# A change to a kernel

A Trainium2 kernel in raw Bass. Each change is traced through the code before it is run; then its result is given, and at the end why.

## The inputs

From the reference program:

~~~python
D_MODEL = 2048
BATCH = 1
SEQ = 256
DEPTH = 2
CHUNK = 64
MIX_A = D_MODEL
MIX_B = D_MODEL
MIX = MIX_A + MIX_B
H_A = 8
DV_A = MIX_A // H_A
DK_A = DV_A // 2
QK_A = H_A * DK_A
H_B = 8
DB = MIX_B // H_B
CONV_W = 4
LRU_C = 8.0
EPS = 1e-6
SEG_SIZES = [2 * QK_A, MIX_A, MIX_A, MIX_A, H_A, H_A, MIX_B, MIX_B]
SPLIT_AT = [int(s) for s in np.cumsum(SEG_SIZES)[:-1]]
N_IN = int(sum(SEG_SIZES))
DEPTH_2 = 4
N_MIXERS = 3
HEAD_DIM = 128
MIX_WIDTH = (3 * D_MODEL) // 4
MIX_HEADS = MIX_WIDTH // HEAD_DIM
MEM_WIDTH = D_MODEL // 4
MEM_HEADS = MEM_WIDTH // HEAD_DIM
BRANCH_WIDTH = MIX_WIDTH + MEM_WIDTH
N_MEM = 256
GMLP_GROUP = 128
Q_BLOCK = 128
DIFF_HEAD_DIM = HEAD_DIM // 2
REL_BUCKETS = 32
REL_MAX_DIST = 128
NEG = -1e30
A_IN = 2 * MIX_WIDTH + MEM_WIDTH + BRANCH_WIDTH
B_IN = 3 * MIX_WIDTH + MIX_HEADS + MEM_WIDTH + BRANCH_WIDTH
C_IN = 3 * MIX_WIDTH + MEM_WIDTH + BRANCH_WIDTH
N_A = (DEPTH_2 + 2) // 3
N_B = (DEPTH_2 + 1) // 3
N_C = DEPTH_2 // 3
def setup_inputs(seed=0):
    out = dict(first_inputs(seed))
    for name, value in second_inputs(seed + 1).items():
        if name != "x":
            out[name + "_2"] = value
    return out
def setup_inputs(seed=0):
    import zlib
    import numpy as np
    out = dict(_drawn_inputs(seed))
    spreads = {}
    factors = {'i_bias': 8.0,
     'head_norm_g': 4.263,
     'b_a': 8.0,
     'b_x': 8.0,
     'mem_norm_g_2': 8.0,
     'mem_q_norm_g_2': 8.0,
     'mem_k_norm_g_2': 8.0,
     'a_ln_g_2': 5.253,
     'a_ln_b_2': 8.0,
     'b_q_norm_g_2': 8.0,
     'b_k_norm_g_2': 8.0,
     'c_q_norm_g_2': 8.0,
     'c_k_norm_g_2': 7.994,
     'c_subln_g_2': 8.0}
    for name, (base, spread) in spreads.items():
        noise = np.random.default_rng([zlib.crc32(name.encode()), seed]).standard_normal(out[name].shape)
        drawn = base * np.exp(spread * noise) if base else spread * noise
        out[name] = __import__('jax').numpy.asarray(drawn.astype(out[name].dtype))
    for name, factor in factors.items():
        out[name] = (out[name] * factor).astype(out[name].dtype)
    return out
~~~

## The kernel

This version passes the check below. Parts that the changes do not touch are left out, as marked.

~~~python
from contextlib import ExitStack
import concourse.bass as bass
import numpy as np
from concourse import mybir
F32 = mybir.dt.float32
F32R = mybir.dt.float32r
ALU = mybir.AluOpType
ACT = mybir.ActivationFunctionType
AX = mybir.AxisListType
P = 128
D = 2048
S = 256
KT = D // P
CH = 512
NB = 8
KB = KT // NB
RING = 4
LEAD = 3
FIRST = 2
MEM_AT = (0, 2, 4, 6)
TBC = 16
EPS = 1e-6
HA = 8
DV = 256
COL_QK, COL_V, COL_O, COL_ZA = 0, 2048, 4096, 6144
COL_G = 8192
COL_XB = 8208
COL_ZB = 10256
MIXW = 1536
MH = 12
NG, HG, QC, LB, LW, BA, BX, LM = 0, 16, 32, 96, 112, 176, 192, 208
NPAR = 224
NG2, FGN, MQ, MK_, BQ, BK, CQ, CK, CS = 0, 64, 80, 84, 88, 89, 90, 91, 92
NPAR2 = 93
C_ID, C_TRI, C_CAUSAL, C_BLK, C_BMUL, C_ONE = 0, 128, 384, 768, 1152, 1280
N_CONST = C_ONE + 1
def bucket_onehot():
    oh = np.zeros((32, 384), np.float32)
    first = BUCKET_FIRST
    for r in range(383):
        rel = r - 255
        n = abs(rel)
        b = n if n < 8 else 8 + sum(n >= f for f in first)
        oh[(16 if rel > 0 else 0) + b, r] = 1.0
    return oh
BUCKET_FIRST = (12, 16, 23, 32, 46, 64, 91)
# ... lines 47 to 54 left out
    for base, m in ((C_CAUSAL, causal), (C_BLK, block)):
# ... lines 56 to 68 left out
        self.src, self.ready, self.dst, self.kt0, self.gain, self.store = src, ready, dst, kt0, gain, store
        self.rs, self.sub, self.taps, self.bias, self.to = rs, sub, taps, bias, to
        self.two, self.cols, self.weights = two, cols, weights
        self.hn, self.g, self.xt, self.chunk, self.at, self.pt, self.ms = hn, g, xt, chunk, at, pt, ms
        self.mode, self.bank, self.gives = mode, bank, gives
        self.times = times
        self.form, self.par, self.emptied, self.order = form, par, emptied, order
BANKS = {
# ... lines 77 to 83 left out
EMPTIED = {"hn": "hn_out", "vt": "vt_out", "cq": "cq_x", "cx": "cx_x", "mv": "mv_out", "to": "to_out",
           "gt": "gt_out", "zb": "zb_out", "ge": "ge_x", "ox": "ox_out"}
TIMES = {"tp_pe": 2, "tp_hi": 2, "tp_lo": 2, "ge_o": 2, "ge_x": 2, "ge_y": 2, "ge_t": 2}
class Plan:
    def __init__(self):
        self.slots = []
        self.at = {}
        self.chunks = 0
        self.blocks = 0
        self.emptier = [None, None]
    def here(self):
        return len(self.slots)
    def piece(self, slot, kind, **kw):
        p = Piece(kind, **kw)
        self.at.setdefault(slot, []).append(p)
        return p
    def empty(self, n):
        self.slots += [None] * n
    def chunk(self, weights, form, src, kind, need=None, order=None, **kw):
        par = self.chunks % 2
        c = Piece("chunk", weights=weights, form=form, src=src, par=par, emptied=self.emptier[par],
                  order=order or range(NB))
        self.chunks += 1
        for i in range(NB):
            self.slots.append((c, i, self.blocks, (need or {}).get(i)))
            self.blocks += 1
        c.done = self.blocks
        e = self.piece(self.here(), kind, chunk=c, **kw)
        self.emptier[par] = (EMPTIED[kind], e)
        return e
    def pair(self, a, b, ends, need=None):
        cs = []
        for weights, form, src, kind, kw in (a, b):
# ... lines 117 to 135 left out
        count, last, holder, used = {}, {}, {}, {}
# ... lines 137 to 153 left out
def make_plan():
    pl = Plan()
    def tp(slot, src, ready, dst, kt0, gain):
        return pl.piece(slot, "tp", src=src, ready=ready, dst=dst, kt0=kt0, gain=gain)
    def tiles(pieces, signal="tp_lo", where=(0, 2, 4, 6)):
        if signal == "tp_lo":
            return {i + h: (signal, p, h) for i, p in zip(where, pieces) for h in range(2)}
        return {i: (signal, p) for i, p in zip(where, pieces)}
    def gate_rows(slot, two):
        pl.piece(slot, "gates_row", two=two)
        for r in range(2):
            pl.piece(slot + 1 + r, "gates_ser", two=two, r=r)
        pl.piece(slot + 3, "gates_sum", two=two)
        if two:
            pl.piece(slot + 4, "gates_exp")
# ... lines 169 to 196 left out
    for l in range(2):
        base = pl.here()
        pl.piece(base + 1, "rs", dst="x")
        pl.piece(base + 4, "rx")
        for j in range(4):
            pl.chunk(("w_in", l, COL_QK + CH * j, 0), "feat", "u", "cq", need=tiles(xt) if j == 0 else None)
            for r in range(2):
                pl.piece(pl.here() + 1 + r, "conv", to="cq", r=r, l=l, taps=QC + 4 * j)
            pl.piece(pl.here() + 3, "cqs", j=j)
        pl.piece(base + 33, "gates_w", cols=16, weights=("w_in", l, COL_G))
        g = pl.piece(base + 36, "gates_mm", xt=xt[3])
        pl.piece(base + 39, "gates_in", g=g, l=l, two=True)
        gate_rows(base + 40, True)
        pl.piece(base + 50, "gates_col", g=g)
        ya, lr = [], []
        for p in range(4):
            pl.chunk(("w_in", l, COL_V + CH * p, 0), "tok", "u", "mv")
            pl.chunk(("w_in", l, COL_O + CH * p, 0), "tok", "u", "to")
            pl.chunk(("w_in", l, COL_ZA + CH * p, 0), "tok", "u", "gt")
            s = pl.here()
            for hh in range(2):
                ms = pl.piece(s + 1 + 2 * hh, "ms", l=l, h=2 * p + hh)
                pl.piece(s + 2 + 2 * hh, "mo", ms=ms, l=l, h=2 * p + hh, hh=hh)
            mf = pl.piece(s + 5, "mf", l=l, p=p)
            ya.append(tp(s + 8, "o", ("mf_out", mf), "y", 4 * p, ("par", l * NPAR + HG + 4 * p, 1)))
        def lru_in(p):
# ... lines 223 to 235 left out
        def lru_gate(p):
            pl.chunk(("w_in", l, COL_ZB + CH * p, 0), "feat", "u", "zb")
            pl.piece(pl.here() + 4, "lrz", l=l, p=p)
            lr.append(pl.piece(pl.here() + 5, "lry", l=l, p=p))
        pl.piece(pl.here() + 5, "load_wax", l=l, p=0)
        lru_in(0)
        for j in range(4):
            pl.chunk(("w_out", l, CH * j, 0), "tok", "y", "ox", j=j, store=False,
                     need=tiles(ya) if j == 0 else None)
        for p in range(4):
# ... lines 246 to 266 left out
    for i in range(4):
# ... lines 268 to 271 left out
        base = pl.here()
        pl.piece(base + 1, "load_kv", i=i)
        need = tiles(xt)
        def gate(grp):
            pl.chunk(w_in + (col_g + CH * grp, 0), "tok", "u", "gt")
        def queries(col, sub, gain, dst, need=None):
            hn = pl.chunk(w_in + (col, 0), "tok", "u", "hn", need=need, rs="x", sub=sub)
            pl.piece(pl.here() + 3, "qt", hn=hn, gain=gain, dst=dst, store=None)
        def attention(mode, grp, slot):
            late = mode == "C"
            for j in range(4):
# ... lines 283 to 297 left out
        if kind == "A":
            pl.piece(base + 3, "wst_in", a=i // 3)
            pl.piece(base + 20, "wst", a=i // 3, r=0)
            pl.piece(base + 21, "wst", a=i // 3, r=1)
            for j in range(3):
                pl.chunk(w_in + (MIXW + CH * j, 0), "tok", "u", "ge", to=("vg", j), need=need)
                pl.piece(pl.here() + 1, "lst", a=i // 3, j=j)
                need = None
            pl.piece(base + 3 + 4 * (i == 0), "rs", dst="x", times="f" if i == 0 else None)
            for j in range(3):
                pl.piece(pl.here() + 2 + j, "ln", a=i // 3, j=j)
# ... lines 309 to 316 left out
                ts.append(tp(pl.here() + 4, "o", ("sv_out", sv), "y", 4 * grp, None))
        else:
            queries(col_mq, 4, ("par2", MQ + i, "mem"), "qt", need=need)
            pl.piece(base + 3, "rs", dst="x")
            gate(3)
            tm = attention("mem", 3, pl.here() - NB + 4)
            if kind == "B":
                pl.piece(base + 5, "rx")
                pl.piece(base + 6, "gates_w", cols=MH, weights=("b_w_in_2", 0, 3 * MIXW))
                g = pl.piece(base + 9, "gates_mm", xt=xt[3])
                pl.piece(base + 12, "gates_in", g=g, l=2, two=False)
                gate_rows(base + 13, False)
            ts = []
            sub, gq, gk = (4, BQ, BK) if kind == "B" else (8, CQ, CK)
            for grp in range(3):
                queries(CH * grp, sub, ("par2", gq, kind), "qt")
                queries(MIXW + CH * grp, sub, ("par2", gk), "kt")
                pl.chunk(w_in + (2 * MIXW + CH * grp, 0), "tok", "u", "vt", rs="x", store=None)
                h = pl.here()
                gate(grp)
                ts.append(attention(kind, grp, h - 3 if kind == "B" else h - 4))
        need = tiles([ts[0], ts[1], tm, ts[2]])
        order = [0, 1, 2, 3, 6, 7, 4, 5]
        xt = []
        oxs = pl.pair(*((("w_out_2", i, CH * j, 0), "tok", "y", "ox", dict(j=j, store=i == 3, order=order))
# ... lines 342 to 352 left out
def log1p_poly(x, s, s2, acc, step, parts=(0, 1, 2)):
    def run(v):
        if 0 in parts:
            step(v.tensor_scalar(s, x, 2.0, None, ALU.add))
            step(v.reciprocal(s, s))
            step(v.tensor_tensor(s, s, x, ALU.mult))
            step(v.tensor_tensor(s2, s, s, ALU.mult))
            step(v.tensor_scalar(acc, s2, 1.0 / 19, None, ALU.mult))
        for part, ks in ((1, (17, 15, 13, 11)), (2, (9, 7, 5, 3))):
            for k in ks if part in parts else ():
                step(v.scalar_tensor_tensor(out=acc, in0=acc, scalar=1.0 / k, in1=s2, op0=ALU.add, op1=ALU.mult))
        if 2 not in parts:
            return
        step(v.scalar_tensor_tensor(out=acc, in0=acc, scalar=1.0, in1=s, op0=ALU.add, op1=ALU.mult))
        step(v.tensor_scalar(acc, acc, 2.0, None, ALU.mult))
    return run
def program(nc, A, out):
    pl = make_plan()
    V, SC_E, T, G = nc.vector, nc.scalar, nc.tensor, nc.gpsimd
    with ExitStack() as ctx:
        def sb(name, shape, dt=F32):
            return ctx.enter_context(nc.sbuf_tensor(name, shape, dt))
        def bank(name, n):
            return ctx.enter_context(nc.psum_tensor(name, [P, n, 512], F32))
        sems = {}
        def sem(name):
            if name not in sems:
                sems[name] = ctx.enter_context(nc.semaphore(name))
            return sems[name]
        RAW = sb("weights_raw", [P, RING, KB, CH])
        WH = sb("weights_hi", [P, RING, KB, CH], F32R)
        WL = sb("weights_lo", [P, RING, KB, CH], F32R)
        ACTS = {"u": (sb("u_hi", [P, KT, S], F32R), sb("u_lo", [P, KT, S], F32R)),
                "y": (sb("y_hi", [P, KT, S], F32R), sb("y_lo", [P, KT, S], F32R))}
        X = sb("x_rows", [P, 2, D])
        CST = sb("constants_sb", [P, N_CONST])
        PAR = sb("params_one", [P, 2 * NPAR])
        PAR2 = sb("params_two", [P, NPAR2])
        PARQ = sb("query_gains", [P, NPAR2])
        SM = sb("smalls", [P, 256])
        QKB = sb("qk_tiles", [P, 4096])
        W = sb("work", [P, 13824])
        ACC = bank("acc", 4)
        TR = bank("tr", 2)
        SCB = bank("sc", 1)
        NMB = bank("nm", 1)
        kvd = nc.dram_tensor("kv_scratch", [4, 2, P, 1024], F32).ap()
        tbd = nc.dram_tensor("bias_scratch", [MH, TBC, 384], F32).ap()
        def view(t, at, *dims):
            n = int(np.prod(dims))
            v = t[:, at:at + n]
            if len(dims) == 2:
                v = v.rearrange("p (a b) -> p a b", b=dims[1])
            if len(dims) == 3:
                v = v.rearrange("p (a b c) -> p a b c", b=dims[1], c=dims[2])
            return v
        ID = CST[:, C_ID:C_ID + P]
        ONE = CST[:, C_ONE:C_ONE + 1].to_broadcast([P, P])
        TZ = view(W, 0, 2, 512)
        SZ = view(W, 1024, 2, 512)
        O = view(W, 2048, 2, 512)
        JK = view(W, 3072, 512)
        VB4 = view(W, 3584, 2, 2, 257)
        TO = view(W, 4612, 2, 512)
        E = view(W, 5636, 384)
        PTM = view(W, 6020, 384)
        XP = view(W, 6404, 4, 259)
        CV = view(W, 7440, 4, 256)
        ZB = view(W, 8464, 4, 256)
        TRB = view(W, 9488, 4, 256)
        TIB = view(W, 10512, 4, 256)
        SQB = view(W, 11536, 4, 256)
        ZT = view(W, 12560, 4, 256)
        ROWS_L = view(W, 10512, 7, 256)
        WGR_L = view(W, 8464, KT, 16)
        QT = view(W, 3584, 4, 256)
        KTB = view(W, 4608, 4, 256)
        VB = view(W, 5632, 2, 512)
        WGR_B = view(W, 5632, KT, 16)
        WGH = ACTS["y"][0][:, 0:8].rearrange("p k (a b) -> p (k a) b", b=P)
        WGL = ACTS["y"][1][:, 0:8].rearrange("p k (a b) -> p (k a) b", b=P)
        SQ = view(W, 6656, 2, 512)
        NBUF = view(W, 7680, 2, 512)
        LBM = [view(W, 8704, 384), view(W, 12560, 384)]
        PB = [view(W, 9216, 512), view(W, 9728, 512)]
        PTB = view(W, 10240, 512)
        BT = [view(W, 10752, 256), view(W, 11008, 256)]
        BM = [view(W, 11264, 384), view(W, 11776, 384)]
        ROWS_B = view(W, 11776, 7, 256)
        TBV = view(W, 12560, 384)
        TBL = view(W, 12160, MH)
        OH = view(W, 12944, 384)
        LNG = view(W, 3584, MIXW)
        LNB = view(W, 5120, MIXW)
        UG = view(W, 4608, 2, 512)
        WS = view(W, 7680, MH, P)
        GX = [view(W, 9728, 512), TZ[:, 0]]
        GT = [view(W, 3072, 512), TZ[:, 1]]
        VG = view(W, 10752, 2, MIXW)
        WAX = view(QKB, 2048, 2, 4, 256)
        FG = view(QKB, 0, D)
        MK = view(QKB, 2048, 4, 256)
        MV = view(QKB, 3072, 2, 512)
        WT = view(QKB, 0, MH, P)
        BSR = view(QKB, 1536, P)
        BST = view(QKB, 1664, MH)
        DG = view(W, 5636, 2, P)
        DG_B = view(W, 9216, 2, P)
        RB = sb("rms_rows", [P, S])
        MGT = sb("mem_gains", [P, 16])
        MGR = view(W, 640, P)
        DECAY = sb("lru_decay", [P, 2, 16])
        at = [0]
        def small(n):
            at[0] += n
            return SM[:, at[0] - n:at[0]]
        SSQ = small(8)
        MS = small(2)
        RSTD = {"x": small(2), "m": small(2), "f": small(2)}
        HALF = {"x": small(2), "m": small(2), "f": small(2)}
        SS = small(16)
        PWH = small(16)
        TW = small(16)
        DEN = small(4)
        R4 = small(4)
        R2 = small(4)
        ST_FLAT = small(36)
        ST = ST_FLAT[:, 0:24].rearrange("p (a b) -> p a b", b=6)
        MVS = small(8).rearrange("p (a b) -> p a b", b=2)
        VV = small(4)
        PW4 = small(4)
        SC4 = small(4)
        GC = small(32)
        NMX = small(4)
        SMX = small(4)
        RR = small(4)
        NLAM = small(1)
        LAMS = small(2)
        MH_ = small(16)
        GB = small(6)
        def wait(eng, name, p):
            if isinstance(p, Piece):
                p = (p.n + 1) * TIMES.get(name, 1)
            if p:
                eng.wait_ge(sem(name), p)
        def ref(eng, r):
            if r is not None and len(r) == 3:
                half(eng, r[0], r[1], r[2])
            elif r is not None:
                wait(eng, r[0], r[1])
        def half(eng, name, p, h):
            eng.wait_ge(sem(name), 2 * p.n + h + 1)
        block = ctx.enter_context(nc.Block())
        def gate_cols(w, raw, cols):
            if cols == MH:
                return w[:, :, 0:MH], raw[:, :, 0:MH]
            return (w[:, :, 0:64].rearrange("p k (g c) -> p k g c", c=32)[:, :, :, 0:HA],
                    raw.rearrange("p k (g c) -> p k g c", c=HA))
        def w_rows(weights, row0, rows, cols):
            name, l, col = weights
            return A[name][l][row0:row0 + rows, col:col + cols]
        def done(p):
            return p.chunk.done
        def param(gain, k):
            if gain[0] == "mg":
                return MGT[:, gain[1] + k:gain[1] + k + 1]
            if gain[0] == "par":
                return PAR[:, gain[1] + k:gain[1] + k + 1]
            c = gain[1] + (k if gain[2] == 1 else 0)
            return PAR2[:, c:c + 1]
        def acc(p):
            return ACC[:, 2 * p.chunk.par:2 * p.chunk.par + 2, :]
        @block.sync
        def _(sp):
            sp.dma_start(CST[:, C_ID:C_ID + P], A["consts"][:, C_ID:C_ID + P]).then_inc(sem("id_in"), 16)
            mem = A["mem_2"][0].rearrange("(t p) d -> p t d", p=P)
            for n in range(pl.here()):
                slot = pl.slots[n]
                if slot:
                    c, i, b, _ = slot
                    if b in MEM_AT:
                        j = MEM_AT.index(b)
                        cs = slice(CH * j, CH * j + CH)
                        sp.dma_start(X[:, :, cs], mem[:, :, cs]).then_inc(sem("x_in%d" % j), 16)
                    if b >= RING:
                        sp.wait_ge(sem("lo_done"), b - RING + 1)
                    name, l, col, row = c.weights
                    src = w_rows((name, l, col), row + c.order[i] * KB * P, KB * P, CH)
                    sp.dma_start(RAW[:, b % RING], src.rearrange("(t p) n -> p t n", p=P)).then_inc(
                        sem("loaded%d" % (b % RING)), 16)
        @block.gpsimd
        def _(pool):
            G.memset(MH_, -0.5).then_inc(sem("pool_const"), 1)
            pool.wait_ge(sem("x_in1"), 16)
            PR = view(W, 0, 5, P)
# ... lines 548 to 567 left out
            for c, name in ((0, "i_bias"), (2, "f_bias")):
                pool.dma_start(GB[0:HA, c:c + 2], A[name].rearrange("l h -> h l"),
                               allow_slow_non_contiguous=True).then_inc(sem("par_in"), 16)
            pool.dma_start(GB[0:MH, 4:5], A["b_b_f_2"].rearrange("l h -> h l"),
                           allow_slow_non_contiguous=True).then_inc(sem("par_in"), 16)
            LAMB = view(W, 1024, 256)
            pool.dma_start(LAMB, bass.AP(tensor=A["c_lam_2"].tensor, offset=0, ap=[[0, P], [1, 256]])
# ... lines 575 to 580 left out
            def bias_in(h):
                for a in range(P // TBC):
                    pool.dma_start(BT[h % 2][TBC * a:TBC * a + TBC],
                                   bass.AP(tensor=tbd.tensor, offset=h * TBC * 384 + P - 1 - TBC * a,
                                           ap=[[383, TBC], [1, 256]])).then_inc(sem("bt_in%d" % (h % 2)), 16)
            def power(src, dst, ready, p, gives, extra=None):
                wait(pool, ready, p)
                G.tensor_tensor(dst, src, MH_[:, 0:src.shape[1]], ALU.pow).then_inc(sem(gives), 1)
            for n in range(pl.here()):
                for p in pl.at[n]:
# ... lines 591 to 645 left out
                    elif k == "wst_in":
                        wait(pool, "ox_out", p.last.get("ox"))
                        pool.dma_start(WS, A["a_w_s_2"][p.a].rearrange("h t s -> t h s")).then_inc(sem("ws_in"), 16)
                        wait(pool, "fn_out", 4)
                        pool.dma_start(BSR[0:MH], A["a_b_s_2"][p.a]).then_inc(sem("ws_in"), 16)
                    elif k == "cb":
                        pool.wait_ge(sem("tb_st"), 16)
# ... lines 653 to 655 left out
                        if p.n + 1 < MH:
                            if p.n:
                                pool.wait_ge(sem("cb_out"), p.n)
                            bias_in(p.n + 1)
                        wait(pool, "lg_l", p.last.get("lg"))
                        pool.wait_ge(sem("bt_in%d" % (p.n % 2)), 16 * (P // TBC) * (p.n // 2 + 1))
                        b, bm = BT[p.n % 2], BM[p.n % 2]
                        G.tensor_tensor(bm[:, 0:128], b[:, 128:256], CST[:, C_BLK:C_BLK + 128], ALU.add)
                        G.tensor_tensor(bm[:, 128:384], b, CST[:, C_BLK + 128:C_BLK + 384], ALU.add).then_inc(sem("cb_out"), 1)
        def stored(p):
            n_ = 0
            for q in ("qt", "vt"):
                r = p.last.get(q)
                while r is not None:
                    n_ += bool(r.store)
                    r = r.last.get(q)
            return n_
        @block.scalar
        def _(act):
            def split(b):
                act.wait_ge(sem("loaded%d" % (b % RING)), 16 * (b // RING + 1))
                if b >= RING:
                    act.wait_ge(sem("mm_done"), b - RING + 1)
                SC_E.activation(WH[:, b % RING], RAW[:, b % RING], ACT.Copy).then_inc(sem("hi_done"), 1)
            steps = [0]
            def step(ins):
                steps[0] += 1
                ins.then_inc(sem("act_step"), 1)
                act.wait_ge(sem("act_step"), steps[0])
            def tanh(dst, src, **kw):
                return SC_E.activation(dst, src, ACT.Tanh, **kw)
            act.dma_start(MGR[0:16], A["mem_norm_g_2"].rearrange("(k p) -> k p", p=P)).then_inc(sem("mg_in"), 16)
            for n in range(pl.here()):
# ... lines 689 to 696 left out
                for p in pl.at[n]:
# ... lines 698 to 766 left out
                    elif k == "tbias":
                        act.wait_ge(sem("tb_pe"), 1)
                        SC_E.activation(TBV[0:MH], NMB[0:MH, 0, 0:384], ACT.Copy).then_inc(sem("tb_out"), 1)
                    elif k == "cqs":
                        wait(act, "cq_c", p)
# ... lines 772 to 779 left out
                    elif k == "gates_row":
                        R = ROWS_L if p.two else ROWS_B
                        h = HA if p.two else MH
                        wait(act, "gl_a", p)
                        SC_E.activation(R[0:h, 2], R[0:h, 2], ACT.Exp, scale=-1.0).then_inc(sem("gl_e"), 1)
                    elif k == "gates_exp":
                        wait(act, "gl_b", last["gates_sum"])
                        SC_E.activation(ROWS_L[0:HA, 4], ROWS_L[0:HA, 4], ACT.Exp, scale=-1.0).then_inc(sem("gl_x"), 1)
                    elif k == "mv":
                        act.wait_ge(sem("mm_done"), done(p))
# ... lines 790 to 809 left out
                    elif k == "ms":
                        wait(act, "ms_arg", p)
                        wait(act, "gc_out", last["gates_col"])
                        SC_E.activation(E[:, 0:256], E[:, 0:256], ACT.Exp, scale=-1.0, bias=GC[:, p.h:p.h + 1])
                        SC_E.activation(E[:, 256:384], E[:, 256:384], ACT.Exp, scale=-1.0,
                                        bias=GC[:, 8 + p.h:9 + p.h]).then_inc(sem("ms_exp"), 1)
                    elif k == "lgate":
                        wait(act, "lw_pe", p)
# ... lines 818 to 859 left out
                    elif k == "pt":
                        wait(act, "pt_pe", p)
                        wait(act, "pv_pe", last.get("pv"))
                        n_ = 512 if p.mode == "mem" else 384
                        SC_E.activation(PTB[:, 0:n_], TR[:, 0, 0:n_], ACT.Copy).then_inc(sem("pt_out"), 1)
                    elif k == "ge":
                        act.wait_ge(sem("mm_done"), done(p))
# ... lines 867 to 883 left out
        def _(dve):
            steps = [0]
            def step(ins):
                steps[0] += 1
                ins.then_inc(sem("dve_step"), 1)
                dve.wait_ge(sem("dve_step"), steps[0])
            def split(b):
                dve.wait_ge(sem("hi_done"), b + 1)
                V.tensor_tensor(WL[:, b % RING], RAW[:, b % RING], WH[:, b % RING].bitcast(F32),
                                ALU.subtract).then_inc(sem("lo_done"), 1)
            def stt(dst, a, scalar, b, op0, op1):
                return V.scalar_tensor_tensor(out=dst, in0=a, scalar=scalar, in1=b, op0=op0, op1=op1)
            for n in range(pl.here()):
# ... lines 897 to 904 left out
                for p in pl.at[n]:
# ... lines 906 to 910 left out
                    elif k == "params":
                        dve.wait_ge(sem("par_pe"), 1)
                        V.tensor_copy(PAR[:, 0:4 * 112], TR[:, 0, 0:4 * 112])
                        step(V.tensor_copy(PAR2[:], TR[:, 1, 0:NPAR2]))
                        V.tensor_copy(SM[:, 250:251], TR[:, 1, 0:1]).then_inc(sem("par_out"), 1)
                        PL = PAR[:].rearrange("p (l c) -> p l c", l=2)
                        LM2 = view(W, 1280, 2, 16)
# ... lines 918 to 920 left out
                        LAMB = view(W, 1024, 4, 64)
# ... lines 922 to 929 left out
                    elif k == "params_log":
                        PL = PAR[:].rearrange("p (l c) -> p l c", l=2)
# ... lines 932 to 1023 left out
                    elif k == "cqs":
                        wait(dve, "cq_t", p)
                        stt(view(QKB, 1024 * p.j, 4, 256), TRB, 1.0, CV, ALU.add, ALU.mult).then_inc(sem("cq_out"), 1)
                    elif k == "gates_w":
                        wait(dve, "wg_hi", p)
# ... lines 1029 to 1032 left out
                    elif k == "gates_in":
                        wait(dve, "gm_pe", p.g)
                        wait(dve, "rx_out", last["rx"])
                        R = ROWS_L if p.two else ROWS_B
                        h = HA if p.two else MH
                        f0 = 32 if p.two else 0
                        c = 2 + p.l
                        if p.two:
                            V.tensor_tensor(R[0:h, 0], NMB[0:h, 0, 0:256], RB[0:h], ALU.mult)
                        step(V.tensor_tensor(R[0:h, 1], NMB[f0:f0 + h, 0, 0:256], RB[f0:f0 + h], ALU.mult))
                        if p.two:
                            V.tensor_scalar(R[0:h, 0], R[0:h, 0], GB[0:h, p.l:p.l + 1], None, ALU.add)
                        V.tensor_scalar(R[0:h, 1], R[0:h, 1], GB[0:h, c:c + 1], None, ALU.add).then_inc(sem("gr_in"), 1)
                        wait(dve, "gr_in", p)
                        stt(R[0:h, 2], R[0:h, 1], -1.0, R[0:h, 1], ALU.mult, ALU.max).then_inc(sem("gl_a"), 1)
                    elif k == "gates_row":
                        R = ROWS_L if p.two else ROWS_B
                        h = HA if p.two else MH
                        r = [R[0:h, j] for j in range(7)]
                        V.memset(r[6], 0.0)
                        wait(dve, "gl_e", p)
                        log1p_poly(r[2], r[3], r[4], r[5], step, (0,))(V)
                    elif k == "gates_ser":
                        R = ROWS_L if p.two else ROWS_B
                        h = HA if p.two else MH
                        r = [R[0:h, j] for j in range(7)]
                        log1p_poly(r[2], r[3], r[4], r[5], step, (1 + p.r,))(V)
                    elif k == "gates_sum":
                        R = ROWS_L if p.two else ROWS_B
                        h = HA if p.two else MH
                        r = [R[0:h, j] for j in range(7)]
                        step(stt(r[1], r[1], 0.0, r[5], ALU.min, ALU.subtract))
                        step(V.tensor_tensor_scan(r[2], r[1], r[6], 0.0, ALU.add, ALU.add))
                        if p.two:
                            step(V.tensor_tensor(r[0], r[0], r[2], ALU.subtract))
                            step(V.tensor_tensor_scan(r[3], r[0], r[0], 0.0, ALU.max, ALU.max))
                            V.tensor_tensor(r[4], r[2], r[3], ALU.add).then_inc(sem("gl_b"), 1)
                        else:
                            V.tensor_scalar(r[3], r[2], -1.0, None, ALU.mult).then_inc(sem("gl_b"), 1)
                    elif k == "gates_col":
                        wait(dve, "gc_pe", p)
                        V.tensor_copy(GC, TR[:, 0, 0:32]).then_inc(sem("gc_out"), 1)
                    elif k == "gt":
                        wait(dve, "gt_t", p)
                        for t in range(2):
                            i = stt(SZ[:, t], TZ[:, t], 1.0, acc(p)[:, t], ALU.add, ALU.mult)
                        i.then_inc(sem("gt_out"), 1)
                    elif k == "ms":
                        wait(dve, "ms_pe", p)
                        V.tensor_tensor(E[:, 0:256], TR[:, 0, 0:256], CST[:, C_TRI:C_TRI + 256], ALU.add)
                        V.tensor_tensor(E[:, 256:384], TR[:, 0, 128:256], CST[:, C_TRI:C_TRI + 128], ALU.add).then_inc(sem("ms_arg"), 1)
                        wait(dve, "ms_exp", p)
                        wait(dve, "mo_pe", last.get("mo"))
                        stt(PTM, SCB[:, 0, 0:384], 0.25 * float(DV // 2) ** -0.5, E, ALU.mult, ALU.mult).then_inc(sem("ms_p"), 1)
                    elif k == "mo":
                        wait(dve, "mo_pe", p)
                        wait(dve, "to_out", last["to"])
                        if p.hh == 0:
                            wait(dve, "tp_pe", last.get("tp"))
                        for t, ps in enumerate((NMB, SCB)):
                            c = slice(256 * p.hh, 256 * p.hh + 256)
                            stt(O[:, t, c], TO[:, t, c], 1.0, ps[:, 0, 0:256], ALU.add, ALU.mult)
                            i = V.tensor_copy(DEN[:, 2 * t + p.hh:2 * t + p.hh + 1], ps[:, 0, 256:257])
                        i.then_inc(sem("mo_out"), 1)
                    elif k == "mf":
                        wait(dve, "mo_out", last["mo"])
                        wait(dve, "gc_out", last["gates_col"])
                        for q in range(4):
                            i = V.bn_stats(ST[:, q], O[:, q // 2, (q % 2) * 256:(q % 2) * 256 + 256])
                        step(i)
                        for q in range(4):
                            V.bn_aggr(MVS[:, q], ST[:, q])
                        step(stt(R4, DEN, -1.0, DEN, ALU.mult, ALU.max))
                        ex = GC[:, 16:32].rearrange("p (a b) -> p a b", b=8)[:, :, 2 * p.p:2 * p.p + 2]
                        r4 = R4.rearrange("p (a b) -> p a b", b=2)
                        step(V.tensor_tensor(r4, r4, ex, ALU.max))
# ... lines 1109 to 1142 left out
                    elif k == "lrz":
                        wait(dve, "lrz_t", p)
                        wait(dve, "lr_out", last["lrs"])
                        step(stt(ZT, ZT, 1.0, ZB, ALU.add, ALU.mult))
                        stt(ZT, SQB, 0.25, ZT, ALU.mult, ALU.mult).then_inc(sem("lrz_y"), 1)
                    elif k == "lry":
                        wait(dve, "yb_hi", p)
# ... lines 1150 to 1157 left out
                    elif k == "fnorm":
                        dve.wait_ge(sem("fg_in"), 16)
                        wait(dve, "rs_hr", last["rs"])
                        wait(dve, "tp_pe", last["tp"])
                        cs = slice(CH * p.j, CH * p.j + CH)
                        for t in range(2):
                            i = stt(X[:, t, cs], X[:, t, cs], RSTD["f"][:, t:t + 1], FG[:, cs], ALU.mult, ALU.mult)
                        i.then_inc(sem("fn_out"), 1)
                    elif k == "lm":
                        wait(dve, "lm_pe", p)
                        V.tensor_reduce(NMX[:, 0:2], SCB[:, 0].rearrange("p (a b) -> p a b", b=256), AX.X, ALU.max,
                                        negate=True).then_inc(sem("lm_mx"), 1)
                    elif k == "lg":
                        wait(dve, "lg_pe", p)
                        wait(dve, "lg_exp", last["lg"].last.get("lg") if p.mode == "C" and p.n > MH else last.get("lg"))
                        src = (NMB if p.m else SCB)[:, 0, 0:384]
                        if p.mode == "B":
                            mask = CST[:, C_CAUSAL:C_CAUSAL + 384]
                        else:
                            mask = BM[p.h % 2]
                            dve.wait_ge(sem("cb_out"), p.h + 1)
                        lb, c = LBM[p.m], 2 * p.m
                        V.tensor_tensor(lb, src, mask, ALU.add).then_inc(sem("lg_l"), 1)
                        wait(dve, "lg_l", p)
                        V.tensor_reduce(NMX[:, c:c + 1], lb[:, 0:128], AX.X, ALU.max, negate=True)
                        V.tensor_reduce(NMX[:, c + 1:c + 2], lb[:, 128:384], AX.X, ALU.max, negate=True).then_inc(sem("lg_mx"), 1)
                    elif k == "pr":
                        q = p.at[-1]
                        wait(dve, q.kind + "_exp", q)
                        if p.mode == "C":
                            step(V.reciprocal(RR, SMX))
                            step(stt(RR[:, 2:4], RR[:, 2:4], NLAM, SMX[:, 0:2], ALU.mult, ALU.mult))
                            cs = (slice(0, 128), slice(128, 384))
                            for t in range(2):
                                i = stt(PB[0][:, cs[t]], PB[1][:, cs[t]], RR[:, 2 + t:3 + t], PB[0][:, cs[t]], ALU.mult, ALU.add)
                            i.then_inc(sem("pt_r"), 1)
                        else:
# ... lines 1195 to 1219 left out
                    elif k == "ge":
                        for t in range(2):
                            dve.wait_ge(sem("ge_x"), 2 * p.n + t + 1)
                            stt(GT[t], GT[t], 1.0 / 0.044715, GX[t], ALU.add, ALU.mult).then_inc(sem("ge_y"), 1)
                        for t in range(2):
                            dve.wait_ge(sem("ge_t"), 2 * p.n + t + 1)
                            dst = VG[:, t, CH * p.to[1]:CH * p.to[1] + CH] if p.to[0] == "vg" else UG[:, t]
                            stt(dst, GT[t], 1.0, GX[t], ALU.add, ALU.mult).then_inc(sem("ge_o"), 1)
                    elif k == "lst":
                        wait(dve, "ge_o", last["ge"])
# ... lines 1230 to 1273 left out
        def _(pe):
            def split3(dst, hi_l, lo_l, hi_r, lo_r, start, stop, **kw):
                T.matmul(dst, hi_l, hi_r, start=start, stop=False, **kw)
                T.matmul(dst, hi_l, lo_r, start=False, stop=False, **kw)
                return T.matmul(dst, lo_l, hi_r, start=False, stop=stop, **kw)
            for n in range(pl.here()):
                slot = pl.slots[n]
                if slot:
# ... lines 1282 to 1284 left out
                    ref(pe, need)
                    pe.wait_ge(sem("lo_done"), b + 1)
                    hi, lo = ACTS[c.src]
                    for t in range(KB):
# ... lines 1289 to 1301 left out
                for p in pl.at[n]:
# ... lines 1303 to 1305 left out
                    if k == "mgain":
                        pe.wait_ge(sem("id_in"), 16)
                        pe.wait_ge(sem("mg_in"), 16)
                        T.transpose(NMB[:, 0, 0:16], MGR[0:16], ID[0:16, 0:16]).then_inc(sem("mg_pe"), 1)
                    elif k == "params":
                        pe.wait_ge(sem("par_in"), 16 * N_PAR_DMA)
                        PR = view(W, 0, 5, P)
                        for j in range(4):
                            T.transpose(TR[:, 0, 112 * j:112 * j + 112], PR[0:112, j], ID[0:112, 0:112])
                        T.transpose(TR[:, 1, 0:NPAR2], PR[0:NPAR2, 4], ID[0:NPAR2, 0:NPAR2]).then_inc(sem("par_pe"), 1)
                    elif k in ("tp", "qt"):
                        if k == "tp":
                            ref(pe, p.ready)
                            src = O if p.src == "o" else X[:, :, CH * int(p.src[1]):CH * int(p.src[1]) + CH]
                        else:
                            wait(pe, "hn_out", p.hn)
                            src = NBUF
                        for j in range(4):
                            for t in range(2):
                                m = T.transpose(TR[:, j // 2, (j % 2) * 256 + t * P:(j % 2) * 256 + t * P + P],
                                                src[:, t, j * P:j * P + P], ID)
                            if j == 3 or (k == "tp" and j == 1):
                                m.then_inc(sem(k + "_pe"), 1)
                    elif k == "rx":
                        wait(pe, "rx_dg", p)
                        dg = DG if p.n < 2 else DG_B
                        for t in range(2):
                            m = T.matmul(NMB[:, 0, P * t:P * t + P], ONE, dg[:, t], start=True, stop=True)
                        m.then_inc(sem("rx_pe"), 1)
                    elif k == "tbias":
                        T.matmul(NMB[0:MH, 0, 0:384], TBL[0:32], OH[0:32], start=True,
                                 stop=True).then_inc(sem("tb_pe"), 1)
                    elif k == "gates_mm":
                        wait(pe, "wg_lo", p)
                        wait(pe, "tp_lo", p.xt)
                        hi, lo = ACTS["u"]
                        for kt in range(KT):
                            m = split3(NMB[:, 0, 0:S], WGH[:, kt], WGL[:, kt], hi[:, kt], lo[:, kt], kt == 0, kt == KT - 1)
                        m.then_inc(sem("gm_pe"), 1)
                    elif k == "gates_col":
                        wait(pe, "gl_x", p)
                        for q, r in enumerate((0, 4)):
                            for t in range(2):
                                m = T.matmul(TR[:, 0, 16 * q + 8 * t:16 * q + 8 * t + 8], ROWS_L[0:HA, r, P * t:P * t + P],
                                             ID[0:HA, 0:HA], start=True, stop=True)
                        m.then_inc(sem("gc_pe"), 1)
                    elif k == "ms":
                        wait(pe, "cq_out", last["cqs"])
                        wait(pe, "gl_x", last["gates_col"])
                        q, kk = QKB[:, 256 * p.h:256 * p.h + 256], QKB[:, 2048 + 256 * p.h:2048 + 256 * p.h + 256]
                        T.matmul(TR[:, 0, 0:256], ID[0:HA, p.h:p.h + 1].to_broadcast([HA, P]), ROWS_L[0:HA, 3],
                                 start=True, stop=True)
                        T.matmul(SCB[:, 0, 0:256], kk[:, 0:P], q, start=True, stop=True)
                        T.matmul(SCB[:, 0, 256:384], kk[:, P:256], q[:, P:256], start=True, stop=True).then_inc(sem("ms_pe"), 1)
                    elif k == "mo":
                        wait(pe, "ms_p", p.ms)
                        wait(pe, "mv_out", last["mv"])
                        T.matmul(NMB[:, 0, 0:257], PTM[:, 0:128], VB4[:, 0, p.hh], start=True, stop=True)
                        T.matmul(SCB[:, 0, 0:257], PTM[:, 128:256], VB4[:, 0, p.hh], start=True, stop=False)
                        T.matmul(SCB[:, 0, 0:257], PTM[:, 256:384], VB4[:, 1, p.hh], start=False, stop=True).then_inc(sem("mo_pe"), 1)
                    elif k == "lgate":
                        wait(pe, "cx_c", last["cx"])
                        pe.wait_ge(sem("wax_in"), 32 * (p.n // 2 + 1))
                        for f in range(4):
                            h, jt = f // 2, f % 2
                            for it in range(2):
                                m = T.matmul(TR[:, h, 256 * jt:256 * jt + 256], WAX[:, p.w, 2 * h + it, jt * P:jt * P + P],
                                             CV[:, 2 * h + it], start=it == 0, stop=it == 1)
                        m.then_inc(sem("lw_pe"), 1)
                    elif k in ("lm", "lg"):
                        wait(pe, "qt_out", last["qt"])
                        if k == "lm":
                            pe.wait_ge(sem("kv_in"), 32 * (p.i + 1))
                            for t in range(2):
                                m = T.matmul(SCB[:, 0, 256 * t:256 * t + 256], QT[:, p.j, P * t:P * t + P], MK[:, p.j],
                                             start=True, stop=True)
                        else:
                            d0, d1 = (0, P) if p.mode == "B" else (64 * p.m, 64 * p.m + 64)
                            dst = (NMB if p.m else SCB)[:, 0]
                            if p.mode == "B":
                                wait(pe, "gl_b", last["gates_sum"])
                            for t in range(2):
                                nk = P * (t + 1)
                                cs = dst[:, P * t:P * t + nk]
                                m = T.matmul(cs, QT[d0:d1, p.j, P * t:P * t + P], KTB[d0:d1, p.j, 0:nk], start=True,
                                             stop=p.mode == "C")
                                if p.mode == "B":
                                    pick = ID[0:MH, p.h:p.h + 1]
                                    T.matmul(cs, pick.to_broadcast([MH, P]), ROWS_B[0:MH, 3, 0:nk], start=False, stop=False)
                                    m = T.matmul(cs, ROWS_B[0:MH, 2, P * t:P * t + P], pick.to_broadcast([MH, nk]),
                                                 start=False, stop=True)
                        m.then_inc(sem(k + "_pe"), 1)
                    elif k == "pt":
                        if p.mode == "C":
                            wait(pe, "pt_r", p.pt)
                        else:
                            wait(pe, p.at[0].kind + "_exp", p.at[0])
                        for q in range(4 if p.mode == "mem" else 3):
                            m = T.transpose(TR[:, 0, P * q:P * q + P], PB[0][:, P * q:P * q + P], ID)
                        m.then_inc(sem("pt_pe"), 1)
                    elif k == "pv":
                        wait(pe, "pt_out", p.pt)
                        if p.mode == "mem":
                            vv, parts = MV, ((0, ((0, 0), (1, 1))), (1, ((2, 0), (3, 1))))
                        else:
                            wait(pe, "vt_out", last["vt"])
                            vv, parts = VB, ((0, ((0, 0),)), (1, ((1, 0), (2, 1))))
                        for t, terms in parts:
                            for e, (blk, kt) in enumerate(terms):
                                m = T.matmul(NMB[:, 0, P * t:P * t + P], PTB[:, P * blk:P * blk + P],
                                             vv[:, kt, P * p.j:P * p.j + P], start=e == 0, stop=e == len(terms) - 1)
                        m.then_inc(sem("pv_pe"), 1)
                    elif k == "wst":
                        pe.wait_ge(sem("ws_in"), 32 * (p.a + 1))
                        for j in range(8 - 4 * p.r):
                            m = T.transpose(TR[:, j // 4, P * (j % 4):P * (j % 4) + P], WS[:, 8 * p.r + j], ID)
                        if p.r:
                            m = T.matmul(TR[:, 1, 0:MH], BSR[0:MH], ID[0:MH, 0:MH], start=True, stop=True)
                        m.then_inc(sem("ws_pe"), 1)
                    elif k == "sv":
                        wait(pe, "ln_out", last["ln"])
                        wait(pe, "ws_out", last["wst"])
                        for t, ps in enumerate((SCB, NMB)):
                            for j in range(4):
# ... lines 1430 to 1432 left out
HEAD = 128
LAM_INIT = 0.8 - 0.6 * float(np.exp(-0.3 * 2))
N_PAR_DMA = 26
_INS = ["x", "norm_g", "w_in", "i_bias", "f_bias", "qk_conv", "head_norm_g", "lru_conv_w", "lru_conv_b", "w_a",
# ... lines 1437 to 1440 left out
def kernel(**inputs):
# ... lines 1442 to 1448 left out
    for name, a in given.items():
        arrays[f"in_{name}_dram"] = a
        args[name] = nc.dram_tensor(f"in_{name}_dram", a.shape, mybir.dt.from_np(a.dtype), kind="ExternalInput").ap()
    out = nc.dram_tensor("out_dram", (1, S, D), F32, kind="ExternalOutput").ap()
# ... lines 1453 to 1456 left out
~~~

## The check

Each version is built for the chip and then run in the instruction-level simulator with its race detector on. The run must end, and the outputs must be finite and agree with the reference within bounds. A version can fail by a data race, a semaphore race, a deadlock, NaN or inf, wrong values, a read of memory that it has not written, or a refusal by the build. The simulator fills memory that was never written with NaN and refuses most reads of bytes that still belong to an earlier tile.

## Change 1, to the kernel above

~~~diff
--- before.py
+++ after.py
@@ -207,7 +207,7 @@
         g = pl.piece(base + 36, "gates_mm", xt=xt[3])
         pl.piece(base + 39, "gates_in", g=g, l=l, two=True)
         gate_rows(base + 40, True)
-        pl.piece(base + 50, "gates_col", g=g)
+        pl.piece(base + 50, "gates_col", g=g, two=True)
         ya, lr = [], []
         for p in range(4):
             pl.chunk(("w_in", l, COL_V + CH * p, 0), "tok", "u", "mv")
@@ -326,6 +326,7 @@
                 g = pl.piece(base + 9, "gates_mm", xt=xt[3])
                 pl.piece(base + 12, "gates_in", g=g, l=2, two=False)
                 gate_rows(base + 13, False)
+                pl.piece(base + 18, "gates_col", g=g, two=False)
             ts = []
             sub, gq, gk = (4, BQ, BK) if kind == "B" else (8, CQ, CK)
             for grp in range(3):
@@ -1050,6 +1051,7 @@
                         h = HA if p.two else MH
                         r = [R[0:h, j] for j in range(7)]
                         V.memset(r[6], 0.0)
+                        V.memset(R[:, 3], 0.0)
                         wait(dve, "gl_e", p)
                         log1p_poly(r[2], r[3], r[4], r[5], step, (0,))(V)
                     elif k == "gates_ser":
@@ -1071,7 +1073,12 @@
                             V.tensor_scalar(r[3], r[2], -1.0, None, ALU.mult).then_inc(sem("gl_b"), 1)
                     elif k == "gates_col":
                         wait(dve, "gc_pe", p)
-                        V.tensor_copy(GC, TR[:, 0, 0:32]).then_inc(sem("gc_out"), 1)
+                        if p.two:
+                            V.tensor_copy(GC, TR[:, 0, 0:32]).then_inc(sem("gc_out"), 1)
+                        else:
+                            gc = GC.rearrange("p (t h) -> p t h", h=16)[:, :, 0:MH]
+                            V.tensor_copy(gc, TR[:, 0, 0:32].rearrange("p (t h) -> p t h", h=16)[:, :, 0:MH]
+                                          ).then_inc(sem("gc_out"), 1)
                     elif k == "gt":
                         wait(dve, "gt_t", p)
                         for t in range(2):
@@ -1177,7 +1184,13 @@
                             mask = BM[p.h % 2]
                             dve.wait_ge(sem("cb_out"), p.h + 1)
                         lb, c = LBM[p.m], 2 * p.m
-                        V.tensor_tensor(lb, src, mask, ALU.add).then_inc(sem("lg_l"), 1)
+                        if p.mode == "B":
+                            wait(dve, "gc_out", last["gates_col"])
+                            stt(lb[:, 0:128], src[:, 0:128], GC[:, p.h:p.h + 1], mask[:, 0:128], ALU.add, ALU.add)
+                            stt(lb[:, 128:384], src[:, 128:384], GC[:, 16 + p.h:17 + p.h], mask[:, 128:384],
+                                ALU.add, ALU.add).then_inc(sem("lg_l"), 1)
+                        else:
+                            V.tensor_tensor(lb, src, mask, ALU.add).then_inc(sem("lg_l"), 1)
                         wait(dve, "lg_l", p)
                         V.tensor_reduce(NMX[:, c:c + 1], lb[:, 0:128], AX.X, ALU.max, negate=True)
                         V.tensor_reduce(NMX[:, c + 1:c + 2], lb[:, 128:384], AX.X, ALU.max, negate=True).then_inc(sem("lg_mx"), 1)
@@ -1343,17 +1356,23 @@
                             m = split3(NMB[:, 0, 0:S], WGH[:, kt], WGL[:, kt], hi[:, kt], lo[:, kt], kt == 0, kt == KT - 1)
                         m.then_inc(sem("gm_pe"), 1)
                     elif k == "gates_col":
-                        wait(pe, "gl_x", p)
-                        for q, r in enumerate((0, 4)):
+                        if p.two:
+                            wait(pe, "gl_x", p)
+                            for q, r in enumerate((0, 4)):
+                                for t in range(2):
+                                    m = T.matmul(TR[:, 0, 16 * q + 8 * t:16 * q + 8 * t + 8],
+                                                 ROWS_L[0:HA, r, P * t:P * t + P], ID[0:HA, 0:HA], start=True, stop=True)
+                        else:
+                            wait(pe, "gl_b", last["gates_sum"])
                             for t in range(2):
-                                m = T.matmul(TR[:, 0, 16 * q + 8 * t:16 * q + 8 * t + 8], ROWS_L[0:HA, r, P * t:P * t + P],
-                                             ID[0:HA, 0:HA], start=True, stop=True)
+                                m = T.matmul(TR[:, 0, 16 * t:16 * t + MH], ROWS_B[0:MH, 2, P * t:P * t + P],
+                                             ID[0:MH, 0:MH], start=True, stop=True)
                         m.then_inc(sem("gc_pe"), 1)
                     elif k == "ms":
                         wait(pe, "cq_out", last["cqs"])
                         wait(pe, "gl_x", last["gates_col"])
                         q, kk = QKB[:, 256 * p.h:256 * p.h + 256], QKB[:, 2048 + 256 * p.h:2048 + 256 * p.h + 256]
-                        T.matmul(TR[:, 0, 0:256], ID[0:HA, p.h:p.h + 1].to_broadcast([HA, P]), ROWS_L[0:HA, 3],
+                        T.matmul(TR[:, 0, 0:256], ID[:, p.h:p.h + 1].to_broadcast([P, P]), ROWS_L[:, 3],
                                  start=True, stop=True)
                         T.matmul(SCB[:, 0, 0:256], kk[:, 0:P], q, start=True, stop=True)
                         T.matmul(SCB[:, 0, 256:384], kk[:, P:256], q[:, P:256], start=True, stop=True).then_inc(sem("ms_pe"), 1)
@@ -1390,9 +1409,7 @@
                                 m = T.matmul(cs, QT[d0:d1, p.j, P * t:P * t + P], KTB[d0:d1, p.j, 0:nk], start=True,
                                              stop=p.mode == "C")
                                 if p.mode == "B":
-                                    pick = ID[0:MH, p.h:p.h + 1]
-                                    T.matmul(cs, pick.to_broadcast([MH, P]), ROWS_B[0:MH, 3, 0:nk], start=False, stop=False)
-                                    m = T.matmul(cs, ROWS_B[0:MH, 2, P * t:P * t + P], pick.to_broadcast([MH, nk]),
+                                    m = T.matmul(cs, ID[:, p.h:p.h + 1].to_broadcast([P, P]), ROWS_B[:, 3, 0:nk],
                                                  start=False, stop=True)
                         m.then_inc(sem(k + "_pe"), 1)
                     elif k == "pt":
~~~

### Trace

1. Hunks in order.
- `gates_col` of the two big layers gets `two=True`.
- Block B gets a third `gates_col` at `base + 18`, with `two=False`.
- `gates_row` on DVE adds `V.memset(R[:, 3], 0.0)`: 128 partitions, W columns 11280..11535 (ROWS_L) or 12544..12799 (ROWS_B).
- DVE `gates_col` branches. B copies 2 x 12 columns of TR bank 0 into GC and increments `gc_out`.
- DVE `lg` in mode B waits on `gc_out` and adds a GC column and the mask with two `stt`, the second giving `lg_l`.
- PE `gates_col` branches. B waits on `gl_b` and does two matmuls from ROWS_B row 2 into TR columns 0..11 and 16..27.
- PE `ms` widens the row broadcast to K=128 over `ROWS_L[:, 3]`.
- PE `lg` in B drops the query-side matmul and widens the key-side one to K=128 over `ROWS_B[:, 3, 0:nk]`.

2. Does the algebra of mode B hold? The removed matmul had lhsT `ROWS_B[0:MH, 2, P*t:...]` and a one-hot rhs, so output row i received `row2[h, P*t+i]` in every column. The new one gives `TR[i, 16*t+h] = row2[h, P*t+i]`, because rhs is the 12x12 identity. The copy keeps h in 0..11 of each 16. For h=0 the scalars are GC columns 0 and 16, for h=5 they are 5 and 21, for h=11 they are 11 and 27. Scores of t=0 sit in columns 0..127 and of t=1 in 128..383, exactly the two `stt` slices. GC has 32 columns, so 27 is inside. TR columns 12..15 and 28..31 are neither written by this piece nor read. Values match.

3. Does the K=128 row broadcast give the same row? The lhsT is identity column h repeated 128 times, and the sum over k picks partition h. It needs partitions 8..127 (or 12..127) of row 3 to be finite, since 0 times NaN is NaN. The memset writes all 128. Afterwards `log1p_poly` uses `r[3]` as its scratch `s`, but only on `[0:h]`, and the last writes (`tensor_tensor_scan(r[3], ...)` for two, `V.tensor_scalar(r[3], r[2], -1.0, ...)` for B) are also on `[0:h]`. The upper partitions keep zero.

4. Can another view spoil the zeros before the reads? For ROWS_L, columns 11280..11535 are the last quarter of TIB. E, PTM, XP, CV, ZB and TRB all end by 10512, and SQB begins at 11536. A TIB write covers full partitions and would already have spoiled partitions 0..7, which `ms` needs up to p=3. For ROWS_B, the overlaps are VG, ZT, TBV and LBM[1]. TBV is named with `[0:MH]` only. LBM[1] is used for `p.m` = 1. The calls setting m are in `attention`, left out, but an LBM[1] write in mode B would cover partitions 0..11 of row 3 too. No view whose printed use touches only the upper partitions of row 3 appears; OH on `[0:32]` starts at 12944, in row 4.

5. Does the memset hit a reader in flight? In block B the previous content is VG, read by PE in `sv`. DVE `gates_in` at base+12 has waited for `gm_pe`, which the PE increments after those matmuls, and PE matmuls complete in program order. For l=1 the earlier TIB users lie behind y, x and u, which `gates_mm` consumes. `gates_in` writes rows 1 and 2, and with `two` also row 0, of the same area before this point, on fewer partitions but in the same old tiles. The `tbias` placement is left out, so its relation to TBV cannot be stated.

6. Same-engine neighbours of the memset: after it come `wait(dve, "gl_e", p)` and `tensor_scalar(s, x, 2.0, ...)`, writing `r[3][0:h]`. That is a write after a write on DVE without a semaphore for the memset itself; `gl_e` can be met from `gates_in` alone. Is it a hazard? The Trainium skill's Vector page warns that the pipeline drain does not make a read-after-write safe; the next op here reads r[2], not the zeroed bytes. The same page describes strict FIFO and an op that starts after the pipe empties, so the two writes land in order. Whether a detector objects to a bare overwrite is not shown. This stays a residual doubt, certain neither way.

7. Does the PE see the memset? For `ms`: memset, stepped DVE ops, `gl_b`, ACT `gates_exp`, `gl_x`, PE. For B: `lg` still has `wait(pe, "gl_b", last["gates_sum"])`. Each `step` waits on a later DVE instruction and DVE is in order, so the memset is complete before `gl_b`. Ordered.

8. Semaphore counts. `gates_col` numbers are 0, 1, 2. `gc_pe` goes 1, 2, 3 and DVE waits for `p.n + 1`, finally 3. `gc_out` likewise; `lg` of B waits for 3. `gl_b`: `gates_sum` n=2 gives 3, incremented in the else branch. `gl_x` has only two increments, and the B branch does not wait on it; `ms` waits with n=0 or 1 only. Each semaphore has one incrementing engine.

9. Slot order in B. `gates_in` is at base+12, the row at +13, series at +14 and +15, sum at +16, column at +18. The first B attention begins three slots before base+40, so `last["gates_col"]` there is n=2. PE at +18 waits for DVE work of +16, and DVE at +18 waits for PE work of +18. PE and DVE walk `pl.at` in the same order, so this pair makes no cycle. No `gates_exp` is queued for B and none is awaited.

10. TR bank 0. The mem attention starts at base+12 and its `pt` pieces also use `TR[:, 0]`. BANKS and the waits at PE lines 1303..1305 are left out. The printed `ms` writes TR after the old `gates_col` with no wait on `gc_out` in its own branch, and `gates_col` itself shows only `gl_x`; `Piece` carries `bank` and `gives`, and `close` keeps `holder`. The hand-over is thus keyed on the kind in unseen lines, and the new piece has the same kind and bank 0. Nothing printed shows it breaking for a third piece.

11. GC reuse: ACT read it as `bias` in the last `ms` of l=1, and its `ms_exp` was awaited by DVE before PTM, long before B overwrites it. DVE reads in `mf` precede too, and the `step` around the `tensor_tensor` that takes `ex` waits for that read. Closed by `wait(dve, "ms_exp", p)` for the ACT reads and by that `step` for the DVE read.

12. Legality. The `stt` has one PSUM tensor (`src`), one SBUF tensor and one `[P, 1]` pointer scalar, within the one-PSUM-input rule. All start at partition 0. Matmul operands are [128,128] against [128,256], at most 256 columns of one bank. `start=True` on QK, then `start=False, stop=True` on the same columns accumulates; `stop=p.mode == "C"` leaves the first open in B. The B `gates_col` operands are 12 partitions each. The two `stt` write lb, and `wait(dve, "lg_l", p)` after the second covers both before the reductions.

13. Weighing: arithmetic, counts and zero fill all close. The riskiest new access is the 128-partition read of row 3, closed by `V.memset(R[:, 3], 0.0)` with `gl_b` behind it. Left over are the unseen bank hand-over for TR and the unfenced memset overwrite. The forecast is that the version should pass, with a data race as the likeliest miss.

Verdict before the run: it passes the check (chance of passing: 81 in 100).

### Result

The version failed with a data race.

~~~text
RaceCondition: Single-core race (core 0)
WRITE(work) without proper synchronization with prior op WRITE(work) which is DVE instruction #293, but this WRITE is only synchronized with DVE instructions through #290.
Prior Instruction I-8323 : DVE Memset out=[dt.float32@work_set+11280:[[13824, 128], [1, 256]]] mode=Const constant=0 
Current Instruction I-8325 : DVE TensorScalarPtr wait:S[gl_e]>=1 out=[dt.float32@work_set+11280:[[13824, 8], [1, 256]]] in=[dt.float32@work_set+11024:[[13824, 8], [1, 256]], 2] op0=AluOpType.add reverse0=False op1=AluOpType.bypass reverse1=False apply_transpose=False is_tensor_scalar_addr=False is_scalar_tensor_tensor=False is_tensor_tensor_scan=False negate_second_output=False  update:S[dve_step]++1
~~~

## Trying a fix

The prior write is the added `V.memset(R[:, 3], 0.0)`, I-8323 and DVE instruction #293: 128 partitions, columns 11280 to 11535. The current write, I-8325, is `tensor_scalar(s, x, 2.0, ...)`, whose `s` is `r[3]` on 8 partitions of those bytes. Its only wait is `gl_e` >= 1. ACT gives that after `gl_a`, which `gates_in` issued before the memset, so it proves DVE only through #290. Step 6 names this pair but trusts queue order. A repair needs the memset's own completion before the first write of `r[3]`. `step` supplies it, incrementing `dve_step` and waiting at once. That line serves all three `gates_row` pieces, `ROWS_B` included. The `r[6]` memset needs nothing more, since several stepped instructions precede the scan that reads it.

~~~diff
--- before.py
+++ after.py
@@ -1052,5 +1052,5 @@
                         r = [R[0:h, j] for j in range(7)]
                         V.memset(r[6], 0.0)
-                        V.memset(R[:, 3], 0.0)
+                        step(V.memset(R[:, 3], 0.0))
                         wait(dve, "gl_e", p)
                         log1p_poly(r[2], r[3], r[4], r[5], step, (0,))(V)
~~~

The memset's completion is now awaited before the polynomial writes row 3, in both big layers and in block B. `step` keeps its own running count and DVE alone increments `dve_step`, so no literal count shifts, and the wait depends only on DVE, so it adds no cycle. The check stopped in the first layer; the unseen TR hand-over to the third `gates_col` and the wide read of `ROWS_B` row 3 remain untested. They look ordered, so a pass is likely. Chance of passing: 84 in 100.

The patched version passed the check.

The pass shows that the stepped memset removes the reported race, and that neither the TR hand-over nor the wide `ROWS_B` read trips this check; the patched version was not run on a chip. It cures the fault and keeps the whole change. DVE gives up issuing past the memset before it completes. The memset could instead go in `gates_in` before the write that gives `gr_in`, whose wait would cover it; that is untested.

## Why change 1 failed

The message shows that queue order is not enough: an overwrite on the same DVE queue needs a completed semaphore wait or an explicit drain. Before the change, `log1p_poly` itself made the first write of row 3 in each gate computation, and each later one followed a `step`.

Harm on a chip is unclear: the Trainium skill's PSUM page gives VectorE as strict FIFO, while its VectorE page denies that the drain is a data-visibility fence.

The trace in hindsight. Step 6 found the exact pair and saw that "`gl_e` can be met from `gates_in` alone", then concluded that "the two writes land in order" and left "a residual doubt". It took FIFO start order and the drain as completion, and applied the warning about the drain only to reads. It also credits the strict FIFO to the Vector page; those words stand on the PSUM page, and the Vector page adds that a next op that is not held starts earlier than the end of the drain. Apart from the fault, step 4's list of views over row 3 of `ROWS_B` omits SQB, which ends at 12560 and so covers columns 12544..12559; its printed use is in the big layers, before block B.

The printed code pointed the other way. `step` makes DVE wait for its own last instruction, and `log1p_poly` wraps every operation in it, including those that rewrite `s` or `acc`. The neighbouring bare `V.memset(r[6], 0.0)` is no precedent, since no other operation of the printed gate code writes row 6. Step 7 proved the memset ordered before the PE read, a later event, and not before the first DVE overwrite. Step 13 then ranked the pair as a mere leftover, beside the TR hand-over, which the patched version passed unchanged.

To carry over. When a later operation of the same engine, matmuls on TensorE apart (except those from different row tiles of one tiling mode), overwrites bytes that an added write has filled, find an explicit drain before the overwrite, or a wait that only the first write's own completion, or that of a later compute instruction on that engine, can satisfy. A wait on another engine's semaphore counts only if its chain starts at or after the first write.
